# A change to a kernel

A Trainium2 kernel in raw Bass. Each change is traced through the code before it is run; then its result is given, and at the end why.

## The inputs

From the reference program:

~~~python
D_MODEL = 1024
BATCH = 1
SEQ = 256
DEPTH = 2
PLE_DIM = 256
HEAD_DIM = 64
DIFF_HEADS = 4
DIFF_QK = 2 * HEAD_DIM
DIFF_V = 2 * HEAD_DIM
FOX_HEADS = 4
FOX_DIM = HEAD_DIM
RET_HEADS = 4
RET_DIM = HEAD_DIM
WA = DIFF_HEADS * DIFF_V
WB = FOX_HEADS * FOX_DIM
WC = RET_HEADS * RET_DIM
MIX_WIDTH = WA + WB + WC
IN_SIZES = (DIFF_HEADS * DIFF_QK, DIFF_HEADS * DIFF_QK, WA, WB, WB, WB, FOX_HEADS, WC, WC, WC, WC)
IN_COLS = sum(IN_SIZES)
Q_BLOCK = 128
RET_CHUNK = 128
RET_THETA = 10000.0
D_FF_DENSE = 2816
N_EXPERTS = 8
TOP_K = 2
D_FF_EXPERT = 3584
N_DENSE = (DEPTH + 1) // 2
N_MOE = DEPTH // 2
EPS = 1e-6
NEG_INF = -1e30
MEM_LEN = 256
GROUP_WIDTH = D_MODEL // 2
D_MIX = 3 * GROUP_WIDTH
MOBA_HEAD_DIM = 64
MOBA_HEADS = GROUP_WIDTH // MOBA_HEAD_DIM
MOBA_BLOCK = 256
MOBA_TOPK = 3
MOBA_Q_CHUNK = 16
HGRN_HEAD_DIM = 128
HGRN_HEADS = GROUP_WIDTH // HGRN_HEAD_DIM
HGRN_CHUNK = 64
MEM_HEAD_DIM = 128
MEM_HEADS = GROUP_WIDTH // MEM_HEAD_DIM
ROPE_THETA = 500000.0
def setup_inputs(seed=0):
    out = dict(first_inputs(seed))
    for name, value in second_inputs(seed + 1).items():
        if name != "x":
            out[name + "_2"] = value
    return out
def setup_inputs(seed=0):
    import zlib
    import numpy as np
    out = dict(_drawn_inputs(seed))
    spreads = {}
    factors = {'ple_norm': 3.995,
     'norm_g_2': 4.072,
     'moba_q_norm_2': 8.0,
     'moba_k_norm_2': 8.0,
     'hgrn_lb_logits_2': 3.449,
     'hgrn_o_norm_2': 6.394,
     'mem_norm_g_2': 8.0,
     'mem_q_norm_2': 8.0,
     'mem_k_norm_2': 8.0}
    for name, (base, spread) in spreads.items():
        noise = np.random.default_rng([zlib.crc32(name.encode()), seed]).standard_normal(out[name].shape)
        drawn = base * np.exp(spread * noise) if base else spread * noise
        out[name] = __import__('jax').numpy.asarray(drawn.astype(out[name].dtype))
    for name, factor in factors.items():
        out[name] = (out[name] * factor).astype(out[name].dtype)
    return out
~~~

## The kernel

This version passes the check below. Parts that the changes do not touch are left out, as marked.

~~~python
import math
from contextlib import ExitStack
import numpy as np
import concourse.bass as bass
from concourse import mybir
F32 = mybir.dt.float32
F32R = mybir.dt.float32r
BF16 = mybir.dt.bfloat16
I32 = mybir.dt.int32
U8 = mybir.dt.uint8
ALU = mybir.AluOpType
ACT = mybir.ActivationFunctionType
AX_X = mybir.AxisListType.X
P = 128
SEQ = 256
NT = SEQ // P
D = 1024
KB = D // P
LAYERS = 2
# ... lines 20 to 27 left out
CHUNK = 512
GROUPS = FF_EXPERT // CHUNK
G = 512
DMIX = 3 * G
# ... lines 32 to 34 left out
HALF = KB * CHUNK // 2
# ... lines 36 to 56 left out
def lam_init(layer):
    return 0.8 - 0.6 * math.exp(-0.3 * layer)
# ... lines 59 to 62 left out
    diff = t[None, :] - t[:, None]
# ... lines 64 to 78 left out
    before = (s < q).astype(np.float32)
# ... lines 80 to 85 left out
def program(nc, io, out, cut=99):
    ctx = ExitStack()
    with ctx:
        place, top = {}, [(nc.sbuf_base + 31) // 32 * 32]
        def sb(name, shape, dt=F32, over=None, skip=0):
            size = int(np.prod(shape[1:])) * {U8: 1, BF16: 2}.get(dt, 4)
            if over is None:
                place[name] = top[0]
                top[0] += (size + 31) // 32 * 32
            else:
                place[name] = place[over] + skip
            return nc.alloc_sbuf_tensor_at(name, shape, dt, offset=place[name])
        def sem(name):
            return ctx.enter_context(nc.semaphore(name))
# ... lines 100 to 105 left out
        y1 = xn
        y2 = yf[:, :].rearrange("p (t d) -> p t d", t=NT)
        fox = yf[0:HEADS4, NT * D:NT * DMIX].rearrange("p (r s) -> p r s", r=4)
        xT_hi = sb("xT_hi", [P, KB, SEQ], F32R)
        xT_lo = sb("xT_lo", [P, KB, SEQ], F32R)
# ... lines 111 to 123 left out
        scr = sb("scr", [P, NT * G])
        sg = sb("sg", [P, NT, 256])
        ident = sb("ident", [P, P])
        causal = sb("causal", [P, P], BF16)
        ident_one = sb("ident_one", [P, P], BF16)
# ... lines 129 to 136 stand in the diff
        bforget = sb("bforget", [HEADS4, LAYERS])
        rope = sb("rope", [P, 2, NT, ROPE_HALF])
# ... lines 139 to 141 left out
        lam = sb("lam", [P, LAYERS])
        stat = sb("stat", [P, 2, 16])
        ssum = sb("ssum", [P, 2, NT])
        mem_sum = sb("mem_sum", [P, NT])
        rowsum = sb("rowsum", [P, 8 * NT])
        negmax = sb("negmax", [P, 8 * NT])
        rinv = sb("rinv", [P, 8 * NT])
        routing = sb("routing", [P, 10, NT, N_EXPERTS])
        forget_rows = sb("forget_rows", [P, NT, HEADS4])
# ... lines 151 to 153 left out
        rst = sb("rst", [P, NT])
# ... lines 155 to 158 left out
        bank = [ctx.enter_context(nc.psum_tensor(f"bank{i}", [P, 512], F32)) for i in range(8)]
# ... lines 160 to 187 left out
        landed = [sem(f"slot{i}_landed") for i in range(RAW)]
        high_done, low_done, pieces_used = sem("high_parts_done"), sem("low_parts_done"), sem("pieces_used")
        high_rows = sem("high_rows_taken")
        first_in = sem("first_in")
        x_in = [sem(f"x_half{j}_in") for j in range(2)]
        first_half = sem("first_piece_half_in")
        early_in, table_ahead = sem("early_consts_in"), sem("table_input_set")
        first_high, first_low = sem("first_piece_half_high"), sem("first_piece_half_low")
        consts_in, p_in, route_in, mem_in = sem("consts_in"), sem("p_in"), sem("route_in"), sem("mem_in")
        final_in, out_written = sem("final_in"), sem("out_written")
        unit_full, unit_act, unit_dve = sem("unit_full"), sem("unit_taken_act"), sem("unit_taken_dve")
        act_step, dve_step = sem("act_step"), sem("dve_step")
        dve_asks, act_answers = sem("dve_asks"), sem("act_answers")
        setup_dve, squares = sem("setup_dve"), sem("squares_summed")
# ... lines 202 to 207 stand in the diff
        out_taken, y_ready = sem("out_banks_taken"), sem("y_ready")
        mem_squares, mem_ready = sem("mem_squares_summed"), sem("mem_rows_ready")
        gates_in = sem("hgrn_gates_in")
        hid_high, hid_ready = sem("hidden_high_ready"), sem("hidden_ready")
        z_used, gate_used = sem("z_used"), sem("gate_used")
        hg_qk, hg_scores, hg_pv = sem("hg_qk_ready"), sem("hg_scores"), sem("hg_pv")
        hg_placed = sem("hg_scores_placed")
        redo_high, redo_low = sem("high_parts_made_again"), sem("low_parts_made_again")
        members_ready, rank_max, route_ready = sem("members_ready"), sem("rank_max_ready"), sem("route_ready")
        moe_names = ("sel", "tfull", "thigh", "tfree", "silu", "hm", "y", "ylow", "step")
        moe_sems = [{n: sem(f"moe{p}_{n}") for n in moe_names} for p in range(2)]
        moe_sems[0].update(high=high_done, low=low_done, used=pieces_used, landed=landed, ring=(0, RAW))
        moe_sems[1].update(ring=EXTRA, high=sem("high_parts_done_overflow"), low=sem("low_parts_done_overflow"),
                           used=sem("pieces_used_overflow"),
                           landed=[sem(f"slot{i}_landed_overflow") for i in range(RAW)])
        stream, pieces_of, piece_size = [], {}, []
        raw_slot, part_slot, raw_loads, landings = [], [], [0] * RAW, []
        offset = [10]
        unit_at, unit_signal, unit_bank, bank_before, on_bank, ring = {}, {}, {}, {}, {}, [0]
# ... lines 227 to 240 left out
        def unit(key, owner, piece=None, on=None):
            owner_count[owner] += 1
            unit_at[key] = (owner, owner_count[owner])
            if on is None:
                on = ring[0] % 4
                ring[0] += 1
            unit_bank[key] = on
            bank_before[key] = on_bank.get(on)
            on_bank[on] = key
            if piece is None:
                full_count[0] += 1
                unit_signal[key] = (unit_full, full_count[0])
            else:
                unit_signal[key] = (pieces_used, piece + 1)
# ... lines 255 to 263 left out
        norm_no = {}
        def plan_norm(name, on=(None,) * 4):
# ... lines 266 to 279 stand in the diff
            for name, c0, w, own0, own1 in MIX1:
                chunk((name, l), (wide if name in ("qa", "ka", "qkb") else deep)(io["w_in"][l], c0, w))
                for i, owner in enumerate((own0, own1)):
                    p = pieces_of[name, l]
                    unit((name, l, i), owner, p[i] if name in ("qa", "ka", "qkb") else p[1],
                         on=places.get((name, i), 6 + i))
                    if (name, i) == ("qkb", 0):
                        unit(("forgetT", l), "dve", on=4)
# ... lines 288 to 297 stand in the diff
                        chunk((name, j), [cols_of(w, 2 * j * P, 2 * P)])
                        unit((name, j), "dve", pieces_of[name, j][0], on=places.get((name, j)))
                    if j == 2:
                        unit(("pT", 0), "dve")
                    if j >= 1:
# ... lines 303 to 312 stand in the diff
                assert PER_EXPERT % (RAW * PARTS) == 0
                moe_first = len(raw_slot)
# ... lines 315 to 371 left out
        att_first, att_n, out_use = {}, 0, {}
# ... lines 373 to 399 left out
        norm_gain = {("mix", 0): 0, ("mix", 1): 1, ("ffn", 0): 2, ("ffn", 1): 3, ("ple", 0): 4, ("ple", 1): 5,
                     ("mix2", 0): 6, ("mix2", 1): 7, ("mem", 0): 8, ("mem", 1): 9}
# ... lines 402 to 407 stand in the diff
            eng.wait_ge(*unit_signal[key])
        def emptied(eng, key):
            owner, n = unit_at[key]
            eng.wait_ge(unit_act if owner == "act" else unit_dve, n)
# ... lines 412 to 414 left out
        def tok(i):
            return slice(i * P, (i + 1) * P)
# ... lines 417 to 442 left out
        loads = [(decay, io["c_decay"].rearrange("p h b t -> p h (b t)")),
                 (rot[:, :, :, :], io["c_rot"]), (a2[:, :], io["c_masks"].rearrange("p n t -> p (n t)")),
                 (inv_rope[:, :], io["c_inv_rope"]),
                 (pos_i[:, :], io["l_positions"])]
# ... lines 447 to 454 stand in the diff
            loads.append((g_mem[:, 0, l, :], io["mem_q_norm_2"][l].partition_broadcast(P)))
            loads.append((g_mem[:, 1, l, :], io["mem_k_norm_2"][l].partition_broadcast(P)))
# ... lines 457 to 464 left out
        def _(sp):
            rows = io["x"][0].rearrange("(t p) d -> p t d", p=P)
            for j in range(2):
                cols = slice(j * CHUNK, (j + 1) * CHUNK)
                sp.dma_start(h[:, :, cols], rows[:, :, cols]).then_inc(x_in[j], 16)
# ... lines 470 to 539 left out
        def _(pe):
# ... lines 541 to 543 left out
            def turn_rows(prefix, rows, blocks):
                for j in blocks:
                    key = (*prefix, j)
                    free_bank(pe, key)
                    for k in range(2):
                        for t in range(NT):
                            last = pe.transpose(bank_of(key)[:, (k * NT + t) * P:(k * NT + t + 1) * P],
                                                rows[:, t, (2 * j + k) * P:(2 * j + k + 1) * P], ident[:, :])
                    last.then_inc(unit_full, 1)
            def turn_h(name, blocks):
                for j in blocks:
                    n = 2 * (j // 2) + 2
                    if name == ("mix", 0):
                        pe.wait_ge(x_in[j // 2], 16)
                    elif name == ("mix", 1):
                        pe.wait_ge(gate_used, n)
                    else:
                        pe.wait_ge(h_part, part_first[norm_src[name]] + n)
                    turn_rows(("norm", name), h, [j])
# ... lines 563 to 570 left out
            def exact(dst, stationary, moving, start, stop):
                pe.matmul(dst, stationary[0], moving[0], start=start, stop=False)
                pe.matmul(dst, stationary[0], moving[1], start=False, stop=False)
                return pe.matmul(dst, stationary[1], moving[0], start=False, stop=stop)
# ... lines 575 to 665 left out
            def attention1(l):
# ... lines 667 to 670 left out
                for i in range(len(RUN1) + 2):
# ... lines 672 to 686 left out
                    if i >= 2:
# ... lines 688 to 694 left out
                        if (name, u) == ("fox", 0):
                            pe.wait_ge(out_taken, out_use["diff", l, 3])
# ... lines 697 to 703 left out
                    if i == 10:
                        pe.wait_ge(rotated, l + 1)
                        for n, key in enumerate((("qcT", l), ("kcT", l))):
                            free_bank(pe, key)
                            for k in range(2):
                                for t in range(NT):
                                    c0 = t * G + (2 * n + k) * P
# ... lines 711 to 725 stand in the diff
                first = att_first["moba", l]
                emptied(pe, ("qm", l, 1))
                emptied(pe, ("kaT2", l, 1))
                for i in range(len(RUN2) + 2):
# ... lines 730 to 735 left out
                    if i >= 2:
                        name, u = RUN2[i - 2]
                        if (name, u) in (("moba", 0), ("moba", 4)):
                            pe.wait_ge(out_taken, out_use["moba", l, 0])
                        if (name, u) == ("memory", 0):
                            pe.wait_ge(out_taken, out_use["moba", l, 1])
# ... lines 742 to 752 left out
            def ret_score(l, u):
                if u >= 2:
                    pe.wait_ge(ret_weights, HEADS4 * l + u - 1)
                rows, blk = slice(64 * (u % 2), 64 * (u % 2) + 64), 6 + u // 2
                b = bank[6 + u % 2]
                pe.matmul(b[:, 0:SEQ], kT[rows, blk, 0:P], qT[rows, blk, :], start=True, stop=True)
                pe.matmul(b[:, SEQ:SEQ + P], kT[rows, blk, tok(1)], qT[rows, blk, tok(1)],
                          start=True, stop=True).then_inc(ret_scores, 1)
            def ret_values(l, w):
                pe.wait_ge(ret_weights, HEADS4 * l + w + 1)
                src = ret_w[:, w, :]
                val = v[:, :, 768 + 64 * w:832 + 64 * w]
                pe.matmul(bank[5][:, w * P:w * P + 64], src[:, 0:P], val[:, 0, :], start=True, stop=True)
                pe.matmul(bank[5][:, w * P + 64:w * P + P], src[:, P:SEQ], val[:, 0, :],
# ... lines 767 to 799 stand in the diff
                w = parts(pieces[c])
                for k in range(2):
                    kk = 2 * block + k
                    rows = (xT_hi, xT_lo) if kk < KB else (yT_hi, yT_lo)
                    for t in range(NT):
                        for j in range(2):
                            last = exact(bank[4 + 2 * t + j][:, :], [x[:, kk % KB, tok(t)] for x in rows],
                                         [x[:, k, j * CHUNK:(j + 1) * CHUNK] for x in w],
                                         (c, k) == (0, 0), (c, k) == (len(pieces) - 1, 1))
                last.then_inc(pieces_used, 1)
# ... lines 810 to 817 stand in the diff
                    w = parts(piece)
                    for f in range(2):
                        for t in range(NT):
                            for c in range(2):
                                at0 = f * SEQ + t * P
                                last = exact(bank[4 + 2 * t + c][:, :], [x[:, j % 2, at0:at0 + P] for x in (hT_hi, hT_lo)],
                                             [x[:, f, c * CHUNK:(c + 1) * CHUNK] for x in w],
# ... lines 825 to 830 stand in the diff
                    if j == 2:
# ... lines 832 to 1086 left out
        def _(act):
# ... lines 1088 to 1095 left out
            def splits(done):
                while split_no[0] <= done + PARTS and split_no[0] != moe_first and split_no[0] < len(raw_slot):
                    split(split_no[0])
                    split_no[0] += 1
            def high_rows_of(key, dst, scales=None):
                filled(act, key)
                for k in range(2):
                    last = act.activation(dst[k], bank_of(key)[:, k * SEQ:(k + 1) * SEQ], ACT.Copy,
                                          scale=1.0 if scales is None else scales[k])
                last.then_inc(high_rows, 1)
# ... lines 1106 to 1109 left out
            def serve_sqrt(n):
                serve(stat[:, 1, 0:n], stat[:, 0, 0:n], ACT.Sqrt)
# ... lines 1112 to 1114 left out
            def sqrt_ahead():
                act.activation(marks[:, 62:63], ident[:, 0:1], ACT.Sqrt)
# ... lines 1117 to 1153 left out
            def mem_sums():
                act.wait_ge(mem_in, 16)
                for t in range(NT):
                    last = act.activation(kT[:, 4 * t:4 * t + 4, :].rearrange("p a b -> p (a b)"), mem_rows[:, t, :], ACT.Square,
                                          accum_out=mem_sum[:, t:t + 1])
# ... lines 1159 to 1170 left out
            def exps(name, u, g):
# ... lines 1172 to 1178 left out
                last.then_inc(att_exp, 1)
            def copy_turned(name, g):
                spans = att_shape(name)[2]
                n = spans[1][0] + spans[1][1]
                act.wait_ge(att_turned, g + 1)
# ... lines 1184 to 1189 stand in the diff
                    if i == 2:
# ... lines 1191 to 1197 stand in the diff
                            act.activation(sg[:, t, :], bank_of(("vgc", l, t))[:, 256:512], ACT.Copy,
# ... lines 1199 to 1212 stand in the diff
                    if 1 <= i <= 10:
                        splits(pieces_of[("va", "vfb", "qkb", "qkc", "vgc")[(i - 1) // 2], l][(i - 1) % 2])
# ... lines 1215 to 1297 left out
            act.activation(high[:, part_slot[0], 0:HALF // 2], raw[:, raw_slot[0], 0:HALF // 2],
                           ACT.Copy).then_inc(first_high, 1)
            act.wait_ge(landed[raw_slot[0]], 16)
            act.activation(high[:, part_slot[0], HALF // 2:HALF], raw[:, raw_slot[0], HALF // 2:HALF],
                           ACT.Copy).then_inc(high_done, 1)
# ... lines 1303 to 1307 left out
            serve_rstd()
            split_next()
# ... lines 1310 to 1326 stand in the diff
                name = ("ffn", l)
                sqrt_ahead()
# ... lines 1329 to 1464 left out
        def _(dve):
# ... lines 1466 to 1472 left out
            def splits(done):
                while split_no[0] <= done + PARTS and split_no[0] != moe_first and split_no[0] < len(raw_slot):
                    split(split_no[0])
                    split_no[0] += 1
            def low_rows_of(key, low_dst, high_src, scales=None):
                high_no[0] += 1
                dve.wait_ge(high_rows, high_no[0])
                for k in range(2):
                    src = bank_of(key)[:, k * SEQ:(k + 1) * SEQ]
                    if scales is None:
                        last = dve.tensor_tensor(low_dst[k], src, high_src[k].bitcast(F32), ALU.subtract)
                    else:
                        last = dve.scalar_tensor_tensor(out=low_dst[k], in0=src, scalar=scales[k],
                                                        in1=high_src[k].bitcast(F32), op0=ALU.mult, op1=ALU.subtract)
                last.then_inc(unit_dve, 1)
            mark_no = [0]
            def mark():
                mark_no[0] += 1
                return dve.tensor_copy(marks[:, mark_no[0]:mark_no[0] + 1], ident[:, 0:1])
            def link(ins):
                steps[0] += 1
                ins.then_inc(dve_step, 1)
                dve.wait_ge(dve_step, steps[0])
# ... lines 1496 to 1499 left out
            def rstd_ask(sums, n, scale):
                asked[0] += 1
                dve.tensor_scalar(stat[:, 0, 0:n], sums, scale, EPS, ALU.mult, ALU.add).then_inc(dve_asks, 1)
# ... lines 1503 to 1549 left out
            def norm_low(name, blocks=range(4)):
                gain = gcols[:, norm_gain[name], :]
                for j in blocks:
                    ks = range(2 * j, 2 * j + 2)
# ... lines 1554 to 1561 left out
            def mem_low(l):
                gain = gcols[:, norm_gain["mem", l], :]
                for j in range(4):
                    ks = range(2 * j, 2 * j + 2)
                    low_rows_of(("memT", l, j), [xm_lo[:, k, :] for k in ks], [xm_hi[:, k, :] for k in ks],
                                [gain[:, k:k + 1] for k in ks])
            def yT2_low(l, blocks):
                for j in blocks:
                    his, los = (xT_hi, xT_lo) if j < 4 else (yT_hi, yT_lo)
                    ks = [(2 * j + k) % KB for k in range(2)]
                    low_rows_of(("yT2", l, j), [los[:, k, :] for k in ks], [his[:, k, :] for k in ks])
            def take(key, dst, src=None):
                filled(dve, key)
# ... lines 1575 to 1589 stand in the diff
                mark().then_inc(out_taken, 1)
                mark().then_inc(h_ready, 1)
            def add_acc(key, l, scaled=False):
                dve.wait_ge(pieces_used, last_piece[key, l] + 1)
# ... lines 1594 to 1596 left out
            def maxima(name, u, g):
                dve.wait_ge(att_scores, g + 1)
                for t, (c0, n) in enumerate(att_shape(name)[2]):
# ... lines 1600 to 1618 stand in the diff
                        key = ("forgetT", l)
                        filled(dve, key)
                        dve.tensor_scalar(fox[:, 0, :], bank_of(key)[0:HEADS4, 0:SEQ], bforget[:, l:l + 1], None,
                                          ALU.add).then_inc(unit_dve, 1)
                        take_scaled(("qkb", l, 1), kT[:, 4:6, :])
                    if i == 8:
                        for t in range(NT):
# ... lines 1626 to 1651 stand in the diff
                        ask(dve.tensor_tensor(fox[:, 1, :], fox[:, 1, :], fox[:, 0, :], ALU.max))
                        ask(dve.tensor_scalar(fox[:, 0, :], fox[:, 0, :], 0.0, None, ALU.min))
                        link(dve.tensor_tensor(fox[:, 0, :], fox[:, 0, :], fox[:, 1, :], ALU.subtract))
                        link(dve.memset(fox[:, 1, :], 1.0))
                        link(dve.tensor_tensor_scan(fox[:, 2, :], fox[:, 1, :], fox[:, 0, :], 0.0, ALU.mult, ALU.add))
# ... lines 1657 to 1664 stand in the diff
                        setup_rest()
                    if i == 8:
# ... lines 1667 to 1671 left out
                def weigh(u):
                    dve.wait_ge(ret_scores, HEADS4 * l + u + 1)
                    dve.tensor_tensor(ret_w[:, u, :], bank[6 + u % 2][:, 0:3 * P], decay[:, u, :],
# ... lines 1675 to 1682 stand in the diff
                                  bank[4][:, :].rearrange("p (h t n) -> p h t n", h=4, t=NT),
                                  per(rinv[:, 0:8].rearrange("p (h t) -> p h t", h=4), 64),
                                  ALU.mult).then_inc(out_taken, 1)
                dve.wait_ge(out_taken, out_use["fox", l] + 1)
                mark().then_inc(y_ready, 1)
# ... lines 1688 to 1724 left out
            def per(x, n):
                return x.unsqueeze(len(x.shape)).to_broadcast([*x.shape, n])
            def gained(rows, heads, n, gain):
                r = stat[:, 1, 0:NT * heads].rearrange("p (t h) -> p t h", t=NT)
                link(dve.tensor_tensor(rows, rows, per(r, n), ALU.mult))
                g4 = gain.unsqueeze(1).unsqueeze(1).to_broadcast([P, NT, heads, n])
                return dve.tensor_tensor(rows, rows, g4, ALU.mult)
            def squares_of(rows, heads, n):
                sq = scr[:, 0:NT * heads * n].rearrange("p (t h n) -> p t h n", t=NT, h=heads)
                link(dve.tensor_tensor(sq, rows, rows, ALU.mult))
                link(dve.tensor_reduce(rinv[:, 0:NT * heads], sq, AX_X, ALU.add))
# ... lines 1736 to 1762 left out
            def setup_rest():
                dve.wait_ge(consts_in, CONSTS)
                link(dve.tensor_copy(rtw_hi[:, :, :], rtw[:, :, :]))
                dve.tensor_tensor(rtw_lo[:, :, :], rtw[:, :, :], rtw_hi[:, :, :].bitcast(F32),
# ... lines 1767 to 1780 stand in the diff
                link(dve.tensor_scalar(lbs[:, 0, :, :], lbs[:, 1, :, :], -1.0, 1.0, ALU.mult, ALU.add))
# ... lines 1782 to 1796 left out
            def mixer(l):
# ... lines 1798 to 1800 left out
                take_scaled(("qa", l, 1), qT[:, 2:4, :], 0.125)
# ... lines 1802 to 1821 stand in the diff
                link(dve.tensor_tensor(yc, yc, per(rinv[:, 0:8].rearrange("p (t h) -> p t h", t=NT), 64),
                                       ALU.subtract))
                head_squares(yc, 4, 64)
# ... lines 1825 to 1848 stand in the diff
                rms(name)
# ... lines 1850 to 1863 left out
                    dve.tensor_tensor(hm[:, j % 2, :], gated[:, j % 2, :], bank_of(("du", j))[:, :],
                                      ALU.mult).then_inc(unit_dve, 1)
# ... lines 1866 to 1875 left out
            LG, TOP, GT, EQ, MEM, EX, RANK, CE, CMB, TMP = range(10)
# ... lines 1877 to 1883 left out
                dve.tensor_tensor(r(LG), bank_of(("logits",))[:, 0:16].rearrange("p (t n) -> p t n", t=NT),
                                  per(rst[:, :], N_EXPERTS), ALU.mult).then_inc(unit_dve, 1)
# ... lines 1886 to 2217 left out
    io = {name: nc.dram_tensor(f"in_{name}", a.shape, _mybir.dt.from_np(a.dtype), kind="ExternalInput").ap()
          for name, a in arrays.items()}
# ... lines 2220 to 2223 left out
~~~

## The check

Each version is built for the chip and then run in the instruction-level simulator with its race detector on. The run must end, and the outputs must be finite and agree with the reference within bounds. A version can fail by a data race, a semaphore race, a deadlock, NaN or inf, wrong values, a read of memory that it has not written, or a refusal by the build. The simulator fills memory that was never written with NaN and refuses most reads of bytes that still belong to an earlier tile.

## Change 1, to the kernel above

~~~diff
--- before.py
+++ after.py
@@ -129,8 +129,8 @@
         masks = sb("masks", [P, LEVELS + 1, P], U8)
         rot = sb("rot", [P, 2, NT, 32])
         gcols = sb("gcols", [P, 10, KB])
-        g_subln = sb("g_subln", [P, LAYERS, P])
-        g_ret = sb("g_ret", [P, LAYERS, 256])
+        y_gain = sb("y_gain", [P, LAYERS, 3])
+        ysum = sb("ysum", [P, 8])
         g_moba = sb("g_moba", [P, 2, LAYERS, 64])
         g_hgrn = sb("g_hgrn", [P, LAYERS, P])
         g_mem = sb("g_mem", [P, 2, LAYERS, P])
@@ -202,6 +202,7 @@
         xn_ready, h_ready, h_part = sem("xn_ready"), sem("h_ready"), sem("h_part_summed")
         att_scores, att_max, att_exp = sem("att_scores"), sem("att_max"), sem("att_exp")
         att_turned, att_copied, att_pv = sem("att_turned"), sem("att_copied"), sem("att_pv")
+        diff_squares = sem("diff_squares_summed")
         cum_ready, rotated, normed = sem("cum_ready"), sem("rotated"), sem("heads_normed")
         ret_scores, ret_weights, ret_pv = sem("ret_scores"), sem("ret_weights"), sem("ret_pv")
         wo_half, gate_silu, rows_ready = sem("wo_first_columns_done"), sem("gate_silu_done"), sem("rows_ready")
@@ -266,14 +267,15 @@
             norm_no[name] = len(norm_no)
             for j in range(4):
                 unit(("norm", name, j), "dve", on=on[j])
-        def plan_front(name, keys, late):
-            base = ring[0]
-            spots = [(base + i) % 4 for i in ((0, 1, 0, 1, 0, 2, 3, 1, 0) if late else (0, 1, 2, 3, 2, 0, 1, 3, 0))]
+        def plan_front(name, keys, late, base=None):
+            up = 0 if base is None else base
+            base = ring[0] if base is None else base
+            spots = [up + (base + i) % 4 for i in ((0, 1, 0, 1, 0, 2, 3, 1, 0) if late else (0, 1, 2, 3, 2, 0, 1, 3, 0))]
             plan_norm(name, spots[0:4])
             unit(("rstd", name), "dve", on=spots[4])
             return dict(zip(keys, spots[5:]))
         MIX1 = (("qa", 0, 512, "dve", "dve"), ("ka", 512, 512, "dve", "dve"), ("va", 1024, 512, "act", "act"),
-                ("vfb", 2048, 260, "dve", "dve"), ("qkb", 1536, 512, "dve", "dve"),
+                ("vfb", 2048, 260, "act", "act"), ("qkb", 1536, 512, "dve", "dve"),
                 ("qkc", 2308, 512, "dve", "dve"), ("vgc", 2820, 512, "act", "act"))
         for l in range(LAYERS):
             places = plan_front(("mix", l), [(name, i) for name in ("qa", "ka") for i in range(2)], l > 0)
@@ -288,10 +290,10 @@
             unit(("qcT", l), "act", on=6)
             unit(("kcT", l), "act", on=7)
             for j in range(4):
-                unit(("yT", l, j), "dve", on=2 + j % 2)
+                unit(("yT", l, j), "dve", on=(0, 0, 6, 7)[j])
             chunk(("wo", l), rows_of(io["w_out"][l], 0, KB))
             if l == 0:
-                places = plan_front(("ffn", l), [("dg", 0), ("du", 0)], True)
+                places = plan_front(("ffn", l), [("dg", 0), ("du", 0)], True, 4)
                 wg, wu, wd = io["dense_w_gate"][0], io["dense_w_up"][0], io["dense_w_down"][0]
                 for j in range(FB_DENSE // 2):
                     for n, (name, w) in enumerate((("dg", wg), ("du", wu))):
@@ -303,10 +305,10 @@
                         chunk(("dd", j - 1), rows_of(wd, 2 * j - 2, 2))
                 chunk(("dd", FB_DENSE // 2 - 1), rows_of(wd, FB_DENSE - 2, 2))
             else:
-                plan_norm(("ffn", l))
-                unit(("logitsT",), "dve")
-                unit(("logits",), "dve")
-                unit(("rank",), "dve")
+                plan_norm(("ffn", l), (4, 5, 6, 7))
+                unit(("logitsT",), "dve", on=4)
+                unit(("logits",), "dve", on=5)
+                unit(("rank",), "dve", on=6)
                 unit(("pT", 1), "dve", on=5)
                 unit(("rank_max",), "dve", on=4)
                 offset[0] += -(len(raw_slot) + offset[0]) % (RAW * PARTS)
@@ -402,6 +404,7 @@
         def parts(piece):
             k, n = piece_size[piece]
             return tuple(x[:, part_slot[piece], 0:k * n].rearrange("p (k n) -> p k n", k=k) for x in (high, low))
+        wo_bank = {(0, 0): 2, (1, 0): 1, (0, 1): 3, (1, 1): 0}
         def bank_of(key):
             return bank[unit_bank[key]]
         def filled(eng, key):
@@ -447,8 +450,8 @@
         loads.append((lbs[:, 0, :, :], io["l_bound_logits"]))
         loads.append((bforget[:, :], io["l_forget_bias"]))
         for l in range(LAYERS):
-            loads.append((g_subln[:, l, :], io["diff_subln"][l].partition_broadcast(P)))
-            loads.append((g_ret[:, l, :], io["ret_gn"][l].partition_broadcast(P)))
+            loads.append((y_gain[:, l, 0:1], io["diff_subln"][l].rearrange("(p o) -> p o", o=1)))
+            loads.append((y_gain[:, l, 1:3], io["ret_gn"][l].rearrange("(k p) -> p k", p=P)))
             loads.append((g_moba[:, 0, l, :], io["moba_q_norm_2"][l].partition_broadcast(P)))
             loads.append((g_moba[:, 1, l, :], io["moba_k_norm_2"][l].partition_broadcast(P)))
             loads.append((g_hgrn[:, l, :], io["hgrn_o_norm_2"][l].partition_broadcast(P)))
@@ -711,15 +714,23 @@
                                     last = pe.transpose(bank_of(key)[:, (k * NT + t) * P:(k * NT + t + 1) * P],
                                                         a2[:, c0:c0 + P], ident[:, :])
                             last.then_inc(unit_full, 1)
-                    if i in (11, 12):
-                        if i == 11:
-                            emptied(pe, ("kcT", l))
-                        else:
-                            pe.wait_ge(out_taken, out_use["fox", l])
-                            ret_values(l, 0)
-                            ret_values(l, 1)
-                        ret_score(l, 2 * (i - 11))
-                        ret_score(l, 2 * (i - 11) + 1)
+                    if i == 11:
+                        emptied(pe, ("kcT", l))
+                        ret_score(l, 0)
+                        ret_score(l, 1)
+                        pe.wait_ge(att_exp, first + 11)
+                        turn_y(l, 0)
+                    if i == 12:
+                        pe.wait_ge(out_taken, out_use["fox", l])
+                        ret_values(l, 0)
+                        ret_values(l, 1)
+                        ret_score(l, 2)
+                        ret_score(l, 3)
+                        turn_y(l, 1)
+                        pe.wait_ge(att_exp, first + 12)
+                        pe.wait_ge(att_copied, first + 11)
+                        emptied(pe, ("yT", l, 0))
+                        output(l, 0, 0)
                 ret_values(l, 2)
                 ret_values(l, 3)
             def attention2(l):
@@ -767,33 +778,37 @@
                           start=True, stop=False)
                 pe.matmul(bank[5][:, w * P + 64:w * P + P], src[:, SEQ:3 * P], val[:, 1, :],
                           start=False, stop=True).then_inc(ret_pv, 1)
-            def mixed(l):
-                def turn_y(j):
-                    pe.wait_ge(y_ready, 3 * l + max(1, j))
-                    turn_rows(("yT", l), y1, [j])
-                turn_y(0)
-                turn_y(1)
-                pe.wait_ge(out_taken, out_use["ret", l] + 1)
-                for c in range(4):
-                    emptied(pe, ("yT", l, c))
-                    if c < 3:
-                        accumulate("wo", l, c, c)
-                    else:
-                        last_accumulate(l)
-                    if c < 2:
-                        turn_y(c + 2)
-            def last_accumulate(l):
-                piece = pieces_of["wo", l][3]
+            def turn_y(l, j):
+                pe.wait_ge(y_ready, 3 * l + max(1, j))
+                turn_rows(("yT", l), y1, [j])
+            def output(l, c, j):
+                piece = pieces_of["wo", l][c]
                 ready(piece)
                 w = parts(piece)
-                for j in range(2):
-                    for k in range(2):
-                        for t in range(NT):
-                            if (j, k, t) == (1, 1, 1):
-                                turn_h(("ffn", l), (0, 1))
-                            last = exact(bank[4 + 2 * t + j][:, :], [x[:, 6 + k, tok(t)] for x in (xT_hi, xT_lo)],
-                                         [x[:, k, j * CHUNK:(j + 1) * CHUNK] for x in w], False, k == 1)
-                    last.then_inc(wo_half if j == 0 else pieces_used, 1)
+                for k in range(2):
+                    for t in range(NT):
+                        if (c, j, k, t) == (3, 1, 1, 1):
+                            turn_h(("ffn", l), (0, 1))
+                        last = exact(bank[wo_bank[t, j]][:, :], [x[:, 2 * c + k, tok(t)] for x in (xT_hi, xT_lo)],
+                                     [x[:, k, j * CHUNK:(j + 1) * CHUNK] for x in w], (c, k) == (0, 0), (c, k) == (3, 1))
+                if j == 1:
+                    last.then_inc(pieces_used, 1)
+                elif c == 3:
+                    last.then_inc(wo_half, 1)
+            def mixed(l):
+                emptied(pe, ("yT", l, 1))
+                output(l, 1, 0)
+                pe.wait_ge(att_copied, att_first["fox", l] + 4)
+                output(l, 0, 1)
+                turn_y(l, 2)
+                output(l, 1, 1)
+                emptied(pe, ("yT", l, 2))
+                output(l, 2, 0)
+                turn_y(l, 3)
+                output(l, 2, 1)
+                emptied(pe, ("yT", l, 3))
+                output(l, 3, 0)
+                output(l, 3, 1)
             def accumulate(key, l, c, block):
                 pieces = pieces_of[key, l]
                 ready(pieces[c])
@@ -810,8 +825,6 @@
             def dense():
                 pairs = FB_DENSE // 2
                 def down(j):
-                    if j == 0:
-                        pe.wait_ge(out_taken, out_use["ffn", 0])
                     pe.wait_ge(hid_ready, j + 1)
                     piece = pieces_of["dd", j][0]
                     ready(piece)
@@ -825,6 +838,7 @@
                                              j == 0 and f == 0, j == pairs - 1 and f == 1)
                     last.then_inc(pieces_used, 1)
                 front(("ffn", 0), [("dg", 0), ("du", 0)], [pieces_of["dg", 0][0], pieces_of["du", 0][0]], True)
+                pe.wait_ge(out_taken, out_use["ffn", 0])
                 for j in range(1, pairs):
                     feature(("dg", j), pieces_of["dg", j][0])
                     feature(("du", j), pieces_of["du", j][0])
@@ -1184,6 +1198,16 @@
                 if g >= 2:
                     act.wait_ge(att_pv, g - 1)
                 act.activation(probsT[:, g % 2, 0:n], bank[2 + g % 2][:, 0:n], ACT.Copy).then_inc(att_copied, 1)
+            def turned_y(l, j):
+                scales = {0: [y_gain[:, l, 0:1]] * 2, 1: [y_gain[:, l, 0:1]] * 2, 2: None,
+                          3: [y_gain[:, l, 1 + k:2 + k] for k in range(2)]}[j]
+                high_rows_of(("yT", l, j), [xT_hi[:, 2 * j + k, :] for k in range(2)], scales)
+            def diff_sums(l, hd):
+                act.wait_ge(out_taken, out_use["diff", l, hd] + 1)
+                for t in range(NT):
+                    last = act.activation(scr[:, 0:P], y1[:, t, hd * P:(hd + 1) * P], ACT.Square,
+                                          accum_out=ysum[:, t * 4 + hd:t * 4 + hd + 1])
+                last.then_inc(diff_squares, 1)
             def attention1(l):
                 first = att_first["diff", l]
                 for i in range(len(RUN1) + 1):
@@ -1191,7 +1215,17 @@
                         act.wait_ge(xn_ready, norm_no["mix", l] + 1)
                         for t in range(NT):
                             take(("va", l, t), v[:, t, 0:512], rst[:, t:t + 1])
+                    if i == 4:
+                        for t in range(NT):
+                            key = ("vfb", l, t)
+                            filled(act, key)
+                            act.activation(forget_rows[:, t, :], bank_of(key)[:, 256:260], ACT.Copy,
+                                           scale=rst[:, t:t + 1])
+                            act.activation(v[:, t, 512:768], bank_of(key)[:, 0:256], ACT.Copy,
+                                           scale=rst[:, t:t + 1]).then_inc(unit_act, 1)
                     if i == 10:
+                        sqrt_ahead()
+                        serve_sqrt(8)
                         act.wait_ge(rotated, l + 1)
                         for t in range(NT):
                             filled(act, ("vgc", l, t))
@@ -1199,14 +1233,17 @@
                                            scale=rst[:, t:t + 1])
                             act.activation(v[:, t, 768:1024], bank_of(("vgc", l, t))[:, 0:256], ACT.Copy,
                                            scale=rst[:, t:t + 1]).then_inc(unit_act, 1)
-                        serve_sqrt(8)
                     if i == 11:
                         take(("qcT", l), flat(qT, 6, 2))
                         take(("kcT", l), flat(kT, 6, 2))
                     if i < len(RUN1):
                         exps(*RUN1[i], first + i)
+                    if i == 12:
+                        turned_y(l, 0)
                     if i >= 1:
                         copy_turned(RUN1[i - 1][0], first + i - 1)
+                    if i in (3, 5, 7, 9):
+                        diff_sums(l, (i - 3) // 2)
                     if i == 6:
                         serve(fox[:, 1, :], fox[:, 1, :], ACT.Exp, scale=-1.0)
                         serve(fox[:, 1, :], fox[:, 1, :], ACT.Ln, bias=1.0)
@@ -1310,17 +1347,14 @@
             for l in range(LAYERS):
                 splits(pieces_of["ka", l][1])
                 attention1(l)
-                def turned_y(j):
-                    high_rows_of(("yT", l, j), [xT_hi[:, 2 * j + k, :] for k in range(2)])
-                turned_y(0)
-                turned_y(1)
-                serve_sqrt(8)
+                turned_y(l, 1)
                 emptied(act, ("vgc", l, 1))
                 act.activation(sg[:, :, :], sg[:, :, :], ACT.Silu).then_inc(gates_in, 1)
+                sqrt_ahead()
+                serve_sqrt(8)
+                turned_y(l, 2)
                 splits(pieces_of["wo", l][0])
-                turned_y(2)
-                splits(pieces_of["wo", l][1])
-                turned_y(3)
+                turned_y(l, 3)
                 splits(last_piece["wo", l] - 1)
                 if l == 1:
                     expert_split(0, moe_sems[0], moe_first, moe_landed, 0)
@@ -1575,15 +1609,15 @@
                 dve.tensor_copy(dst, bank_of(key)[:, :] if src is None else src).then_inc(unit_dve, 1)
             def flat(tensor, c0, n):
                 return tensor[:, c0:c0 + n, :].rearrange("p a b -> p (a b)")
-            def add_half(j, scaled=False):
+            def add_half(j, scaled=False, banks={(t, j): 4 + 2 * t + j for t in range(NT) for j in range(2)}):
                 cols = slice(j * CHUNK, (j + 1) * CHUNK)
                 for t in range(NT):
                     if scaled:
-                        dve.scalar_tensor_tensor(out=h[:, t, cols], in0=bank[4 + 2 * t + j][:, :],
+                        dve.scalar_tensor_tensor(out=h[:, t, cols], in0=bank[banks[t, j]][:, :],
                                                  scalar=rst[:, t:t + 1], in1=h[:, t, cols], op0=ALU.mult,
                                                  op1=ALU.add).then_inc(h_part, 1)
                     else:
-                        dve.tensor_tensor(h[:, t, cols], h[:, t, cols], bank[4 + 2 * t + j][:, :],
+                        dve.tensor_tensor(h[:, t, cols], h[:, t, cols], bank[banks[t, j]][:, :],
                                           ALU.add).then_inc(h_part, 1)
             def added(key, l):
                 dve.wait_ge(h_part, part_first[key, l] + 4)
@@ -1600,19 +1634,26 @@
                     i = u * NT + t
                     last = dve.tensor_reduce(negmax[:, i:i + 1], bank[g % 2][:, c0:c0 + n], AX_X, ALU.max, negate=True)
                 last.then_inc(att_max, 1)
+            def turned_y(l, j):
+                ks = range(2 * j, 2 * j + 2)
+                scales = {0: [y_gain[:, l, 0:1]] * 2, 1: [y_gain[:, l, 0:1]] * 2, 2: None,
+                          3: [y_gain[:, l, 1 + k:2 + k] for k in range(2)]}[j]
+                low_rows_of(("yT", l, j), [xT_lo[:, k, :] for k in ks], [xT_hi[:, k, :] for k in ks], scales)
             def attention1(l):
                 first = att_first["diff", l]
                 ya = y1[:, :, 0:512].rearrange("p t (h n) -> p t h n", h=4)
-                second = scr[:, :].rearrange("p (t h n) -> p t h n", t=NT, h=4)
+                def diff_out(hd):
+                    dve.wait_ge(att_pv, first + 2 * hd + 2)
+                    r = rinv[:, 4 * hd:4 * hd + 4]
+                    link(dve.reciprocal(r, rowsum[:, 4 * hd:4 * hd + 4]))
+                    link(dve.tensor_scalar(r[:, 2:4], r[:, 2:4], lam[:, l:l + 1], None, ALU.mult))
+                    o = bank[4 + hd % 2][:, :].rearrange("p (n t d) -> p n t d", n=2, t=NT)
+                    link(dve.tensor_tensor(ya[:, :, hd, :], o[:, 0], per(r[:, 0:2], P), ALU.mult))
+                    for t in range(NT):
+                        last = dve.scalar_tensor_tensor(out=ya[:, t, hd, :], in0=o[:, 1, t, :], scalar=r[:, 2 + t:3 + t],
+                                                        in1=ya[:, t, hd, :], op0=ALU.mult, op1=ALU.add)
+                    last.then_inc(out_taken, 1)
                 for i in range(len(RUN1)):
-                    if i == 4:
-                        for t in range(NT):
-                            key = ("vfb", l, t)
-                            filled(dve, key)
-                            dve.tensor_scalar(forget_rows[:, t, :], bank_of(key)[:, 256:260], rst[:, t:t + 1], None,
-                                              ALU.mult)
-                            dve.tensor_scalar(v[:, t, 512:768], bank_of(key)[:, 0:256], rst[:, t:t + 1], None,
-                                              ALU.mult).then_inc(unit_dve, 1)
                     if i == 5:
                         take_scaled(("qkb", l, 0), qT[:, 4:6, :], 0.125)
                     if i == 6:
@@ -1626,26 +1667,16 @@
                             filled(dve, ("qkc", l, t))
                             dve.tensor_scalar(a1[:, t * G:(t + 1) * G], bank_of(("qkc", l, t))[:, :], rst[:, t:t + 1],
                                               None, ALU.mult).then_inc(unit_dve, 1)
-                    if i in (4, 6, 8, 10):
-                        hd = (i - 4) // 2
-                        dve.wait_ge(att_pv, first + i - 2)
-                        r = rinv[:, 4 * hd:4 * hd + 4]
-                        link(dve.reciprocal(r, rowsum[:, 4 * hd:4 * hd + 4]))
-                        link(dve.tensor_scalar(r[:, 2:4], r[:, 2:4], lam[:, l:l + 1], None, ALU.mult))
-                        o = bank[4 + hd % 2][:, :].rearrange("p (n t d) -> p n t d", n=2, t=NT)
-                        dve.tensor_tensor(ya[:, :, hd, :], o[:, 0], per(r[:, 0:2], P), ALU.mult)
-                        dve.tensor_tensor(second[:, :, hd, :], o[:, 1], per(r[:, 2:4], P),
-                                          ALU.mult).then_inc(out_taken, 1)
-                    if i == 10:
-                        dve.wait_ge(out_taken, out_use["diff", l, 3] + 1)
-                        link(dve.tensor_tensor(ya, ya, second, ALU.subtract))
-                        squares_of(ya, 4, P)
-                        rstd_ask(rinv[:, 0:8], 8, 1.0 / P)
                     maxima(*RUN1[i], first + i)
+                    if i in (3, 5, 7, 9):
+                        diff_out((i - 3) // 2)
+                    if i == 9:
+                        dve.wait_ge(diff_squares, 4 * (l + 1))
+                        rstd_ask(ysum[:, :], 8, 1.0 / P)
                     if i == 10:
                         rstd_answer(8)
-                        link(gained(ya, 4, P, g_subln[:, l, :]))
-                        mark().then_inc(y_ready, 1)
+                        r = stat[:, 1, 0:8].rearrange("p (t h) -> p t h", t=NT)
+                        dve.tensor_tensor(ya, ya, per(r, P), ALU.mult).then_inc(y_ready, 1)
                     if i == 6:
                         emptied(dve, ("forgetT", l))
                         link(dve.tensor_scalar(fox[:, 1, :], fox[:, 0, :], -1.0, None, ALU.mult))
@@ -1657,8 +1688,6 @@
                         dve.tensor_scalar(fox[:, 3, :], fox[:, 2, :], -1.0, None, ALU.mult).then_inc(cum_ready, 1)
                     if 1 <= i <= 9:
                         splits(pieces_of[("va", "vfb", "qkb", "qkc", "vgc")[(i - 1) // 2], l][(i - 1) % 2])
-                    if i == 11:
-                        splits(pieces_of["vgc", l][1])
                     if (l, i) == (0, 1):
                         setup_lambda()
                     if (l, i) == (0, 2):
@@ -1675,8 +1704,11 @@
                                       ALU.mult).then_inc(ret_weights, 1)
                 weigh(0)
                 weigh(1)
+                turned_y(l, 0)
+                splits(pieces_of["vgc", l][1])
                 weigh(2)
                 weigh(3)
+                turned_y(l, 1)
                 dve.wait_ge(att_pv, first + len(RUN1))
                 link(dve.reciprocal(rinv[:, 0:8], rowsum[:, 0:8]))
                 dve.tensor_tensor(y1[:, :, 512:768].rearrange("p t (h n) -> p h t n", h=4),
@@ -1767,14 +1799,14 @@
                                   ALU.subtract).then_inc(setup_dve, 1)
                 dve.tensor_copy(masks[:, :, :].rearrange("p n t -> p (n t)"), a2[:, :])
                 for l in range(LAYERS):
-                    link(dve.tensor_scalar(g_subln[:, l, :], g_subln[:, l, :], 1.0 - lam_init(l), None, ALU.mult))
+                    link(dve.tensor_scalar(y_gain[:, l, 0:1], y_gain[:, l, 0:1], 1.0 - lam_init(l), None, ALU.mult))
                 link(dve.tensor_tensor(lbs[:, 1, 0, :], lbs[:, 0, 1, :], lbs[:, 0, 0, :], ALU.subtract))
             def setup_lambda():
                 ask(dve.tensor_reduce(stat[:, 0, 0:4], scr[:, 512:768].rearrange("p (n d) -> p n d", n=4),
                                       AX_X, ALU.add))
-                link(dve.tensor_tensor(lam[:, :], stat[:, 1, 0:2], stat[:, 1, 2:4], ALU.subtract))
+                link(dve.tensor_tensor(lam[:, :], stat[:, 1, 2:4], stat[:, 1, 0:2], ALU.subtract))
                 for l in range(LAYERS):
-                    link(dve.tensor_scalar(lam[:, l:l + 1], lam[:, l:l + 1], lam_init(l), None, ALU.add))
+                    link(dve.tensor_scalar(lam[:, l:l + 1], lam[:, l:l + 1], -lam_init(l), None, ALU.add))
             def setup_tables():
                 ask(mark())
                 link(dve.memset(lbs[:, 1, 0, :], 0.0))
@@ -1802,20 +1834,15 @@
                 if l == 0:
                     dve.wait_ge(early_in, EARLY)
                     setup()
-                splits(pieces_of["ka", l][0])
                 take_scaled(("ka", l, 0), kT[:, 0:2, :])
                 take_scaled(("ka", l, 1), kT[:, 2:4, :])
+                splits(pieces_of["ka", l][0])
                 splits(pieces_of["ka", l][1])
                 attention1(l)
-                def turned_y(j):
-                    ks = range(2 * j, 2 * j + 2)
-                    low_rows_of(("yT", l, j), [xT_lo[:, k, :] for k in ks], [xT_hi[:, k, :] for k in ks])
                 dve.wait_ge(ret_pv, HEADS4 * (l + 1))
                 yc = y1[:, :, 768:1024].rearrange("p t (h n) -> p t h n", h=4)
                 dve.tensor_copy(yc.rearrange("p t h n -> p h t n"),
                                 bank[5][:, :].rearrange("p (h t n) -> p h t n", h=4, t=NT)).then_inc(out_taken, 1)
-                turned_y(0)
-                turned_y(1)
                 dve.wait_ge(out_taken, out_use["ret", l] + 1)
                 link(dve.tensor_reduce(rinv[:, 0:8], yc, AX_X, ALU.add))
                 link(dve.tensor_scalar(rinv[:, 0:8], rinv[:, 0:8], 1.0 / 64, None, ALU.mult))
@@ -1825,24 +1852,22 @@
                 r = stat[:, 1, 0:8].rearrange("p (t h) -> p t h", t=NT)
                 link(dve.tensor_tensor(yc, yc, per(r, 64), ALU.mult))
                 ycf = y1[:, :, 768:1024]
-                link(dve.tensor_tensor(ycf, ycf, g_ret[:, l, :].unsqueeze(1).to_broadcast([P, NT, 256]), ALU.mult))
                 dve.wait_ge(gates_in, l + 1)
                 dve.tensor_tensor(ycf, ycf, sg[:, :, :], ALU.mult).then_inc(y_ready, 1)
+                turned_y(l, 2)
                 splits(pieces_of["wo", l][0])
-                turned_y(2)
-                splits(pieces_of["wo", l][1])
-                turned_y(3)
+                turned_y(l, 3)
                 splits(last_piece["wo", l] - 2)
                 name = ("ffn", l)
                 if l == 1:
                     expert_split(0, moe_sems[0], moe_first, 0)
                 dve.wait_ge(wo_half, l + 1)
-                add_half(0)
+                add_half(0, banks=wo_bank)
                 if l == 0:
                     splits(last_piece["wo", l] - 1)
                     norm_low(name, (0, 1))
                 dve.wait_ge(pieces_used, last_piece["wo", l] + 1)
-                add_half(1)
+                add_half(1, banks=wo_bank)
                 if l == 1:
                     norm_low(name, (0, 1))
                 added("wo", l)
~~~

### Trace

1. The diff in order, without judgement.
 - `g_subln`, `g_ret` give way to `y_gain` [P,2,3] and `ysum` [P,8].
 - New semaphore `diff_squares`.
 - `plan_front` gains `base`; `vfb` becomes an act unit; `yT` goes to banks 0, 0, 6, 7; both ffn plans move to banks 4 to 7.
 - `wo_bank` puts the wo accumulators in banks 2, 1, 3, 0. The gain loads become per-partition columns.
 - PE: `turn_y(l,0)`, `turn_y(l,1)` and `output(l,0,0)` move into attention1; `mixed` is rewritten; the `out_taken` wait moves from `down(0)` to after `front`.
 - ACT: `turned_y` with scales, `diff_sums`, vfb takes, `sqrt_ahead`, moved serves and splits.
 - DVE: `diff_out` at i = 3, 5, 7, 9, `turned_y` with scales, negated `lam`, moved splits, `add_half(banks=wo_bank)`.

2. Space and loads. Per partition, 1024 + 2048 bytes go and 32 + 32 (padded) come, so space shrinks. There are still two loads per layer in those lines, so a total counted over `loads` holds. Column 0 takes 128 values; columns 1 and 2 take ret_gn[k*128+p]. All of `y_gain` is written by DMA before any use.

3. Do the gains still mean the same? y block 2j+k is transposed, so the partition is the column within 128. For j = 0, 1 each block is one diff head, so `y_gain[:, l, 0:1]` is right; block 6+k takes column 1+k. `setup_rest` scales column 0 by 1-lam_init after `consts_in`, and it runs at (0,2). ACT reads it only after `yT0` is filled, which follows `y_ready` from DVE i = 10. Gain and gate are both products, so their order does not matter. Values agree.

4. Sign of lambda: `lam` is now exp2 - exp1 - lam_init, the negative of the old one. `diff_out` adds o1 * r * lam instead of subtracting it. It is set at (0,1), before its first use at i = 3. The write of `ya` is linked before the in-place `scalar_tensor_tensor`, whose in0 is PSUM and in1 SBUF, with a [P,1] scalar. Legal.

5. Does the diff_out / diff_sums chain block? At DVE i = 3 `att_pv, first+2` needs units 0 and 1, whose pv PE issues at i = 2 and i = 3, unit 1's after ACT's copy of unit 1 at ACT i = 2. ACT `diff_sums(0)` follows its exps(3) and copy(2), and waits for DVE's `out_taken`. At the last, hd = 3: DVE i = 9 waits first+8 (unit 7, PE i = 9), ACT i = 9 sums, and DVE waits `diff_squares` 4(l+1). Four increments per layer match. The ask then comes at DVE i = 9 and ACT serves at i = 10 before exps(10); DVE `rstd_answer` follows maxima(10). No cycle.

6. Is scr shared badly? ACT writes `scr[:, 0:P]` twice per head, on an engine the Trainium skill's PSUM page calls strict FIFO, and nobody reads it. The old code kept `second` over all of scr from i = 4 to 10, so DVE's other work in that span left it alone; `setup_lambda` and `setup_rest` stand at i = 1 and 2. DVE's later squares come after `diff_squares`. `ysum[t*4+hd]` matches "(t h)". The scaling of `ya` at i = 10 follows the sums, so ACT's reads are over.

7. Bank 0 for `yT0`. With `first` even, unit 10 scores into bank 0 and unit 11 into bank 1. PE i = 11 waits `att_exp, first+11`, so unit 10 has been exponentiated, which itself follows its maxima. `turn_y(l,1)` reuses bank 0 through `free_bank`, which waits for DVE's `yT0`. ACT's `turned_y(l,0)` at i = 12 overwrites xT_hi blocks 0 and 1; the transposes come after the vgc matmuls on PE, so x is no longer read.

8. wo banks. `output(l,0,0)` writes banks 2 and 1: `att_copied, first+11` covers unit 10 in bank 2, `att_exp, first+12` covers unit 11 in bank 1. `output(l,0,1)` writes 3 and 0: `att_copied ... +4` covers unit 11 in bank 3, and `emptied yT1` was waited for in bank 0. Each half starts at (c,k) = (0,0) and stops at (3,1), one accumulation per bank. Closed.

9. Order of the tail. PE i = 12: ret_values 0, 1, ret_score 2, 3, `turn_y1`, then output. DVE: weigh 0, 1, `turned_y0`, splits, weigh 2, 3, `turned_y1`. ACT: `turned_y0`, copy of unit 11, `turned_y1`. Weigh 2 needs ret_score 2, issued before PE asks for `yT0`. `turn_y1` needs `yT0` emptied, which precedes weigh 2. No loop.

10. Could a wo piece be wanted before its split? wo0 and wo1 are both held until `output(0,1)`. ACT's `splits(vgc[1])` at i = 10 reaches vgc[1]+PARTS, and DVE does it after `turned_y0`; with two or more part slots that includes wo1. With exactly two part slots wo2 needs wo0 used, which `output(0,1)` signals before `turn_y2`, and wo3 needs wo1 used, signalled by `output(1,1)`. `pieces_used` rises in order 0, 1, 2, 3. The value of PARTS is left out.

11. The moved `splits(ka[0])` after both ka takes: ka[1] must already be split by earlier calls. Lines 1798 to 1800 are left out, so this cannot be fully closed; no printed line shows a failure.

12. Banks 6 and 7 for `yT2`, `yT3`: ret_scores 2 and 3 were read by weigh 2 and 3, and `ret_values` 2 and 3 made PE wait for those. The fox output in bank 4 is taken before `y_ready` 3l+2, and ret in bank 5 before 3l+3; PE waits both before `turn_h` writes banks 4 and 5.

13. Dense. `plan_front(..., 4)` gives norms 4, 5, 4, 5, rstd 4, dg0 6, du0 7. Ring features in 0 to 3 wait `out_taken, out_use["ffn", 0]`, after the wo adds. `down(0)` writes banks 4 to 7 only after `hid_ready` 1, which needs dg0 and du0 consumed and follows the norm and rstd takes. For l = 1, norm blocks 2 and 3 need all four `h_part` increments, so banks 0 to 3 are added by then. The expert code's banks are left out.

14. Unit counts. On act the plan is va, vfb, vgc, qcT, kcT, and ACT runs i = 2, 4, 10, 11 in that order. On dve qkb0, forgetT, qkb1, qkc, then yT 0 to 3 keep theirs. forget_rows is written before v's increment. `rst` is covered by the `xn_ready` wait at i = 2. `high_rows` is counted in the same order on both engines.

15. Weighing: no fault follows from the printed lines. The riskiest new accesses are the wo accumulators in score and transpose banks, closed by `pe.wait_ge(att_exp, first + 12)`, `att_copied` and `emptied`. What remains is the moved ka split and the expert banks. The forecast is that the version passes.

Verdict before the run: it passes the check (chance of passing: 77 in 100).

### Result

The version was refused by the build.

~~~text
ValueError: Your last dimension for in_ret_gn ap.ap=[[1, 128], [128, 2]] isn't contiguous! This results in O(n) DMAs for 1 element each. Fix or silence with `dma_start(..., allow_slow_non_contiguous=True)` or `with nc.allow_non_contiguous_dma(reason=...)`, which add [1, 1] padding
  line 2246, in kernel: program(nc, io, out)
  line 467, in program: @block.sync
  line 537, in _: sp.dma_start(dst, source).then_inc(consts_in, 16)
~~~

## Trying a fix

The build refuses the source of a load. `io["ret_gn"][l]` holds 256 consecutive values, and `.rearrange("(k p) -> p k", p=P)` turns them into `[[1, 128], [128, 2]]`: 128 partitions one element apart, then two columns 128 elements apart. Both pairs belong to `in_ret_gn`. The last dimension therefore steps by 128, not 1, so each of the 256 values is a run of its own. The change set this off when it replaced the `partition_broadcast(P)` load of `g_ret` by the load of `y_gain[:, l, 1:3]`; the traceback reaches it through `sp.dma_start(dst, source)`. A repair has to put value k*128+p in column 1+k without such a last dimension. The `diff_subln` load beside it fills one column from 128 consecutive values as `[P, 1]`, so the two halves of `ret_gn` can be loaded that way, one per column. Permission for slow access would only silence the refusal.

~~~diff
--- before.py
+++ after.py
@@ -452,5 +452,7 @@
         for l in range(LAYERS):
             loads.append((y_gain[:, l, 0:1], io["diff_subln"][l].rearrange("(p o) -> p o", o=1)))
-            loads.append((y_gain[:, l, 1:3], io["ret_gn"][l].rearrange("(k p) -> p k", p=P)))
+            for k in range(2):
+                loads.append((y_gain[:, l, 1 + k:2 + k],
+                              io["ret_gn"][l][k * P:(k + 1) * P].rearrange("(p o) -> p o", o=1)))
             loads.append((g_moba[:, 0, l, :], io["moba_q_norm_2"][l].partition_broadcast(P)))
             loads.append((g_moba[:, 1, l, :], io["moba_k_norm_2"][l].partition_broadcast(P)))
~~~

Each new source is 128 adjacent values followed by a dimension of one element, the form of the `diff_subln` load that precedes it in `loads`. Columns 1 and 2 still receive the values that both `turned_y` helpers expect, and no space changes. The new risk is two more increments of 16: `CONSTS` stands on a left-out line and is likely counted from `loads`, but a fixed number would be too low. The expert banks and moved splits also remain untested. Chance of passing: 74 in 100.

The patched version failed with a data race.

~~~text
RaceCondition: Single-core race (core 0)
WRITE(scr_67) without proper synchronization with prior op WRITE(scr_67) which is Activation instruction #41, but this WRITE is only synchronized with Activation instructions through #37.
Prior Instruction I-11513 : ACT Activation wait:S[out_banks_taken]>=1 out=[dt.float32@scr_67_set:[[1024, 128], [1, 128]], dt.float32@ysum_76_set:[[8, 128], [1, 1]]] in=[dt.float32@yf_53_set:[[3072, 128], [1, 128]], 0, 1, 0] func=ActivationFunctionType.Square 
Current Instruction I-11514 : ACT Activation out=[dt.float32@scr_67_set:[[1024, 128], [1, 128]], dt.float32@ysum_76_set+4:[[8, 128], [1, 1]]] in=[dt.float32@yf_53_set+1024:[[3072, 128], [1, 128]], 0, 1, 0] func=ActivationFunctionType.Square  update:S[diff_squares_summed]++1
~~~

### A second try, on top of the first

The first cause held: the build now accepts the loads, and a second fault that the refusal hid shows. Both instructions are the two squares of the first `diff_sums`: I-11513 for t = 0 waits `out_banks_taken` 1 and writes its sum to `ysum` column 0, and I-11514 for t = 1 writes its sum to column 4 and raises `diff_squares_summed`. Both write the same 128 columns, `scr[:, 0:P]`, with no wait between them; the second is synchronized with ACT only through #37, while the first is #41. That nobody reads `scr` does not excuse a write after a write, and step 6 of the trace leaned on queue order. Later heads write the same place. A repair needs separate places, waits or an explicit drain. `scr` holds NT * G = 1024 columns, exactly one block of P for each t * 4 + hd, so separate places need no semaphore.

~~~diff
--- before.py
+++ after.py
@@ -1208,5 +1208,6 @@
                 act.wait_ge(out_taken, out_use["diff", l, hd] + 1)
                 for t in range(NT):
-                    last = act.activation(scr[:, 0:P], y1[:, t, hd * P:(hd + 1) * P], ACT.Square,
+                    last = act.activation(scr[:, (t * 4 + hd) * P:(t * 4 + hd + 1) * P],
+                                          y1[:, t, hd * P:(hd + 1) * P], ACT.Square,
                                           accum_out=ysum[:, t * 4 + hd:t * 4 + hd + 1])
                 last.then_inc(diff_squares, 1)
~~~

The eight squares of a layer now write disjoint blocks, 0 to 7, and the last ends at column 1024. The next layer's writes follow `out_taken` waits on DVE, which had waited for `diff_squares`. DVE's read of `scr[:, 512:768]` stands at i = 1, before the first head, and the old `second` also covered all of `scr` during these units. The risk is another unsynchronized access among the moved activations or in left-out code, which this early race hid. Chance of passing: 69 in 100.

The patched version passed the check.

The run confirms both patches together for the check: the loads build and no race remains; the patched version was not run on a chip. The second patch removes the race by giving each write its own bytes and adds no wait; the first gives the loads a form that the build accepts. That `CONSTS` follows `loads` was a guess at a left-out line, and no printed line shows it. "during these units" is wrong for the first head: `second` was first written at i = 4, `diff_sums` first runs at i = 3.

## Why change 1 failed

The rule of the refusal comes from the message: in raw Bass, as here, a last dimension whose elements do not adjoin is refused unless the call or an enclosing context allows it. The DMA page of the Trainium skill says that such a dimension lowers to one descriptor per element; the refusal is the builder's. Before the change `partition_broadcast(P)` kept each gain's own contiguous run as the last dimension. The repaired loads still bring one element per partition and column, now in an accepted form.

The second rule comes from the race detector: two ACT writes to the same bytes need a wait or an explicit drain that orders them, though one engine makes both and even where nobody reads the bytes. It does not reach every engine: the three matmuls of `exact` write one `dst` with no wait between them, and the kernel passes. Before the change each head's `second` was one DVE write to that head's own columns.

On a chip. The build refuses this version, so no program exists and nothing reaches a chip.

The trace in hindsight. Step 2 went wrong. It closed the loads with "columns 1 and 2 take ret_gn[k*128+p]", checking which value lands where and how many loads there are, but not whether the source pattern is one that the build accepts. The index it wrote down already showed the fault: with k last, the step is 128. The neighbouring `diff_subln` line, which ends in a dimension of size 1, showed the contrast. The legality check in step 4 was made only for the vector operands.

Step 6 also closed too easily. It named the repeated write to `scr[:, 0:P]` and let it pass because the queue is strict FIFO and nobody reads the bytes. No printed wait stands between the two activations of one head, and once the loads built, the race detector stopped on exactly that pair. With a block of `scr` for each activation, the patched version passed.

Step 15 carried both omissions into the forecast: it says that no fault follows from the printed lines and leaves the ka split and the expert banks open, although the refused load and the repeated write are printed lines. Step 5, on the order between DVE and ACT, holds.

To carry over. When a change to a raw Bass kernel replaces a broadcast load by a rearranged DRAM view, write out the view's [step, count] pairs: in raw Bass a last dimension with count above 1 and step above 1 is refused by this builder unless the call or an enclosing `nc.allow_non_contiguous_dma` allows it. Correct values at each index do not settle that. Give each throwaway output its own place, a wait or an explicit drain as well: the race detector refuses a second ACT write to the same bytes that no wait or drain orders after the first, even with no reader.
